# A change to a kernel

A Trainium2 kernel in raw Bass. Each change is traced through the code before it is run; then its result is given, and at the end why.

## The inputs

From the reference program:

~~~python
D_MODEL = 2048
BATCH = 1
SEQ = 256
DEPTH = 1
N_MIXERS = 4
HEAD_DIM = 128
N_HEADS = D_MODEL // HEAD_DIM
Q_BLOCK = 128
EPS = 1e-6
FOX_FGATE_BIAS = 2.0
MLA_Q_RANK = 512
MLA_KV_RANK = 512
MLA_NOPE = 128
MLA_ROPE = 64
MLA_V = 128
ROPE_THETA = 10000.0
SGU_CHUNK = 128
SGU_WIDTH = D_MODEL
SGU_GROUP_DIM = 128
SGU_GROUPS = SGU_WIDTH // SGU_GROUP_DIM
D_FF = 5632
CONV_WIDTH = 3
CHUNK = 64
HG_HEADS = 8
HG_DK = 128
HG_DV = 128
HG_WIDTH = HG_HEADS * HG_DV
AT_HEADS = 16
AT_DH = 64
AT_WIDTH = AT_HEADS * AT_DH
LEFT_CHUNKS = 8
BAND = (LEFT_CHUNKS + 1) * CHUNK
REL_CLIP = 256
N_REL = 2 * REL_CLIP + 1
D_FF_2 = 4 * D_MODEL
N_BRANCH = 2
D_IN = 4 * HG_WIDTH + 3 * AT_WIDTH + N_BRANCH * D_MODEL
SPLIT_POINTS = (HG_WIDTH, 2 * HG_WIDTH, 3 * HG_WIDTH, 4 * HG_WIDTH,
                4 * HG_WIDTH + AT_WIDTH, 4 * HG_WIDTH + 2 * AT_WIDTH, 4 * HG_WIDTH + 3 * AT_WIDTH)
_drawn_inputs = setup_inputs
def setup_inputs(seed=0):
    out = dict(first_inputs(seed))
    for name, value in second_inputs(seed + 1).items():
        if name != "x":
            out[name + "_2"] = value
    return out
def setup_inputs(seed=0):
    import zlib
    import numpy as np
    out = dict(_drawn_inputs(seed))
    spreads = {}
    factors = {'ffn_conv_b': 7.111,
     'hg_norm_w_2': 25.502,
     'rel_bias_2': 24.554,
     'norm_mix_w_2': 6.469,
     'norm_mlp_w_2': 16.437,
     'norm_final_w_2': 7.393}
    for name, (base, spread) in spreads.items():
        noise = np.random.default_rng([zlib.crc32(name.encode()), seed]).standard_normal(out[name].shape)
        drawn = base * np.exp(spread * noise) if base else spread * noise
        out[name] = __import__('jax').numpy.asarray(drawn.astype(out[name].dtype))
    for name, factor in factors.items():
        out[name] = (out[name] * factor).astype(out[name].dtype)
    return out
~~~

## The kernel

This version passes the check below. Parts that the changes do not touch are left out, as marked.

~~~python
from contextlib import ExitStack
import numpy as np
import concourse.bass as bass
from concourse import mybir
ALU = mybir.AluOpType
ACT = mybir.ActivationFunctionType
AX_X, AX_XY = mybir.AxisListType.X, mybir.AxisListType.XY
F32 = mybir.dt.float32
F32R = mybir.dt.float32r
U8 = mybir.dt.uint8
P = 128
T = 256
TT = T // P
D = 2048
KT = D // P
EPS = 1e-6
BIG = 1e30
CW = 512
JT = CW // P
# ... lines 20 to 22 left out
SPC = KT // SLOT_K
NCH = D // CW
FOX_H = 16
GROUPS = FOX_H // JT
D_FF = 5632
FFN1 = D_FF // CW
# ... lines 29 to 31 left out
AT_D = 64
# ... lines 33 to 68 left out
def build_program(nc, a, out):
    with ExitStack() as ctx:
# ... lines 71 to 78 left out
        B_hi, B_lo = sb("B_hi", [P, KT, T], F32R), sb("B_lo", [P, KT, T], F32R)
# ... lines 80 to 89 left out
        scratch = sb("scratch", [P, 15, 1024])
        ident = const[:, C_ID:C_ID + P]
        def unit(k):
            return scratch[:, k, :]
# ... lines 94 to 110 left out
        acc = ctx.enter_context(nc.psum_tensor("acc", [P, 8, CW], F32))
# ... lines 112 to 114 left out
        turn_ps = acc[:, 4:6, :].rearrange("p b c -> p (b c)")
# ... lines 116 to 132 left out
        turned, turn_act, turn_dve = sem("turned"), sem("turn_act"), sem("turn_dve")
# ... lines 134 to 137 left out
        z2_out, merged_out, res2_out = sem("z2_out"), sem("merged_out"), sem("res2_out")
# ... lines 139 to 145 left out
        qk_block, qk_sent, qk_back, qk_kept = sem("qk_block"), sem("qk_sent"), sem("qk_back"), sem("qk_kept")
        half_block, half_sent, half_back, half_scaled = (
            sem("half_block"), sem("half_sent"), sem("half_back"), sem("half_scaled"))
        cum_out, gate_in, bias_made = sem("cum_out"), [sem(f"gate_in{g}") for g in range(GROUPS)], sem("bias_made")
# ... lines 150 to 152 left out
        gate_sig, gated = sem("gate_sig"), sem("gated")
        zeroed, filled = sem("zeroed"), sem("filled")
        lv_ready, lv_done, lv_kept = sem("lv_ready"), sem("lv_done"), sem("lv_kept")
        hg_mixed, hg_square, hg_sums, hg_rstd, hg_normed = (
            sem("hg_mixed"), sem("hg_square"), sem("hg_sums"), sem("hg_rstd"), sem("hg_normed"))
# ... lines 158 to 166 left out
        R2 = R1 + rounds(3 * GROUPS * SPC)
        R3 = R2 + rounds(NCH * SPC)
        B3 = rounds(2 * SPC + NCH * JT // SLOT_K)
        R4 = R3 + FFN1 * B3
# ... lines 171 to 175 left out
        R_END = R7 + FFN2 * B7
        F1 = rounds(3 * SPC)
        U1 = rounds(2 * SPC)
        U2 = rounds(SPC)
# ... lines 180 to 186 stand in the diff
                + [(c, k) for c in (2, 3) for k in range(8)])
        OUT1_END = [14, 16, 24, 32]
        RES1_AT = [20, 23, 30]
        GATE_COL = [4 * HG_W + 3 * AT_W + k * CW for k in range(8)]
# ... lines 191 to 201 stand in the diff
                if 0 <= p - b - 4 <= 3 * LEVELS and (p - b - 4) % 3 == 0:
# ... lines 203 to 209 stand in the diff
            steps = []
            for g, b in enumerate(AT_AT):
                for j in range(8):
                    for kind, at in (("mix", 2 * j + 5), ("turn_p", 2 * j + 3), ("score", 2 * j + 1)):
# ... lines 214 to 225 left out
        stage_q, stage_k = unit(0), unit(1)
        v_sb, sq_sb = unit(2), unit(3)
        qT, kT = unit(4)[:, 0:T], unit(4)[:, T:2 * T]
        cum = unit(5)[0:FOX_H, 0:T]
        logf = unit(5)[:, 2 * T:2 * T + TT * FOX_H].rearrange("p (t c) -> p t c", t=TT)
        until = unit(5)[:, 3 * T:4 * T]
        fw_raw = unit(6)[:, 0:256]
        f_lin = unit(6)[0:2 * FOX_H, 320:320 + T]
        f_logit, f_abs = unit(6)[:, 256:288], unit(6)[:, 288:320]
        fw = C_hi[:, 0:2, :].rearrange("p j t -> p (j t)").rearrange("p (k n) -> p k n", k=KT)
        fw_hi, fw_lo = fw[:, :, 0:FOX_H], fw[:, :, FOX_H:2 * FOX_H]
        gates = scratch[:, 9:15, :].rearrange("p u c -> p (u c)").rearrange("p (h b c) -> p h b c", h=FOX_H, b=3)
        level_rows = unit(7)
        qk_rows = nc.dram_tensor("qk_rows", (2, P, 1024), F32, kind="Internal").ap()
        fox_x, fox_q, fox_k = unit(6), unit(8), unit(5)
        at_x, at_q, at_k = (unit(1), unit(0)), unit(13), unit(14)
        cum_rows = nc.dram_tensor("cum_rows", (FOX_H, 3, P), F32, kind="Internal").ap()
        prob = unit(7)[:, 0:768].rearrange("p (b c) -> p b c", b=2)
        tabs = unit(8)[:, 0:5 * P].rearrange("p (k c) -> p k c", k=5)
        mix_rows = unit(8)[0:KT, 5 * P:6 * P]
        g_T, u_T, s_T = unit(1), unit(2), unit(3)
        up_q, up_x, up_t, up_f = unit(0), unit(5), unit(6), unit(7)
        up_rows = nc.dram_tensor("up_rows", (P, 1024), F32, kind="Internal").ap()
        v_pad = scratch[:, 2:4, :].rearrange("p t (h d) -> p t h d", d=P)
        biased = scratch[:, 4:6, :].rearrange("p u c -> p (u c)").rearrange("p (h t) -> p h t", t=T)
        rel_rows = scratch[:, 11:13, :].rearrange("p u c -> p (u c)").rearrange("p (h t) -> p h t", t=T)
        q2T, k2T = unit(6)[:, 0:T], unit(6)[:, T:3 * T].rearrange("p (u t) -> p u t", u=2)
        h_q, h_k, run, rest = unit(4), unit(5), unit(6), unit(7)
        h_v, h_g = unit(8), unit(9)
        Z = [unit(10), unit(11)]
        near, far = unit(12), unit(13)[:, 0:CW]
# ... lines 257 to 262 stand in the diff
            return u.rearrange("p (b j t q) -> p t j b q", b=4, j=JT, t=TT)[:, t]
        def of_quads(u, j):
            return u.rearrange("p (a j t q) -> p j t a q", a=4, j=JT, t=TT)[:, j]
        def block_columns(u, t):
            return u.rearrange("p (b j t q) -> p t b j q", b=4, j=JT, t=TT)[:, t]
        def tokens(u):
# ... lines 269 to 274 stand in the diff
        def _(sp):
            x = a["x"].rearrange("b (t p) d -> p (b t) d", p=P)
            def load(R, p, w, row, col, wait=True):
# ... lines 278 to 302 left out
            with sp.Fori(1, GROUPS) as g:
# ... lines 304 to 352 left out
        def _(pe):
# ... lines 354 to 369 left out
            def turn(src, n):
                pe.wait_ge(turn_act, n)
                pe.wait_ge(turn_dve, n)
                for j in range(JT):
                    for t in range(TT):
                        m = pe.transpose(turn_ps[:, j * T + t * P:j * T + (t + 1) * P], src(t, j), ident)
                m.then_inc(turned, 1)
            def halves(u):
                return lambda t, j: u[:, t * CW + j * P:t * CW + (j + 1) * P]
# ... lines 379 to 411 left out
            def first_steps(p):
# ... lines 413 to 415 left out
                if p == 1:
                    pe.wait_ge(turn_dve, TN_X + 1)
# ... lines 418 to 420 left out
                if p in (2, 4):
                    pe.wait_ge(turn_dve, TN_X + 1 + p // 2)
                if p == 4:
                    turn_tabs()
                if p == 6:
                    pe.wait_ge(turn_dve, NCH)
# ... lines 427 to 442 left out
            def cumulate():
# ... lines 444 to 446 left out
                pe.matmul(acc[0:FOX_H, 7, P:T], logf[:, 1, :], until[:, 0:P], start=False, stop=True).then_inc(cum_turned, 1)
# ... lines 448 to 495 left out
            for p, (c, k) in enumerate(OUT1):
# ... lines 497 to 499 left out
                if k == 0:
                    if c == 0:
                        pe.wait_ge(z1_first, 3 * GROUPS)
# ... lines 503 to 505 left out
                if p == 0:
                    pe.wait_ge(mixed_lo, FOX_H - JT)
                if p == 12:
                    pe.wait_ge(mixed_lo, FOX_H)
                gemm(R2, p, B_hi, B_lo, k, BK[c % 2], k == 0, k == SPC - 1, late)
            def ups1(R, i, first=False):
                for p in range(2 * SPC):
                    c, s = divmod(p, SPC)
                    if first:
                        if p == 0:
                            pe.wait_ge(res1_out, 3)
                            pe.wait_ge(turn_dve, TN_RES1 + 3)
# ... lines 518 to 520 left out
                        if p == 6:
                            pe.wait_ge(turn_dve, TN_RES1 + 4)
# ... lines 523 to 525 left out
            def downs(R, p0, banks, free, ready, steps=None, operand=(C_hi, C_lo)):
                for q in range(2 * NCH):
# ... lines 528 to 532 left out
                    if s == 0 and free[n]:
                        pe.wait_ge(*free[n])
                    gemm(R, p0 + q, *operand, s, banks[n], s == 0, s == 1)
            ups1(R3, 0, first=True)
            def pass1(R, i, banks=D1_BANKS, steps=None):
                ups1(R, i)
                downs(R, 2 * SPC, banks, [None, None, (down1_out, 4 * i - 3), (down1_out, 4 * i - 2)], (gated, i), steps)
            def last_value(q):
                if q == 2:
                    pe.wait_ge(up1_out, 2 * FFN1)
                    turn(halves(up_q), TN_VALUE)
            def down1_steps(q):
                if q >= 3 and q % 2 == 1:
                    m = (q - 3) // 2
                    pe.wait_ge(down1_out, 4 * (FFN1 - 1) + m + 1)
                    turn(chunk_of_resid(m), TN_DOWN1 + m)
            with pe.Fori(1, FFN1 - 1) as i:
                pass1(R3 + U1 + B3 * (i - 1), i)
            pass1(R4 - 2 - B3, FFN1 - 1, D1_TURN, last_value)
            downs(R4 - 2, 0, D1_LAST, [None, (down1_out, 4 * (FFN1 - 1) - 1), (down1_out, 4 * (FFN1 - 1) + 1), (down1_out, 4 * (FFN1 - 1))], (gated, FFN1),
                  down1_steps, (B_hi, B_lo))
            def level(g, k):
                n = (LEVELS + 1) * g + k
                o = turn_ps if k % 2 == 0 else pair3
                pe.wait_ge(lv_ready, n + 1)
# ... lines 558 to 565 stand in the diff
                    z = Z[k % 2]
                    for j in range(JT):
                        m = pe.matmul(o[:, j * P:(j + 1) * P], z[:, j * T:j * T + P], z[:, j * T + P:(j + 1) * T],
                                      start=True, stop=True)
                else:
                    s, t = (h_k, h_q) if k == 0 else (Z[k % 2], Z[k % 2])
# ... lines 572 to 575 left out
            def hg_mix(g):
                pe.wait_ge(lv_kept, (LEVELS + 1) * (g + 1))
                pe.wait_ge(z2_out, 4 * g + 3)
                v = halves(h_v)
# ... lines 580 to 584 left out
                    pe.matmul(o, far[:, j * P:(j + 1) * P], v(0, j), start=True, stop=False)
                    m = pe.matmul(o, near[:, (2 * j + 1) * P:(2 * j + 2) * P], v(1, j), start=False, stop=True)
                m.then_inc(hg_mixed, 1)
            def at_step(kind, g, j):
# ... lines 589 to 597 stand in the diff
                    turn_probs(n, j % 2)
                if kind == "mix":
                    pe.wait_ge(probs_kept, n + 1)
                    pe.wait_ge(z2_out, 8 + 6 * g + 3)
# ... lines 602 to 611 left out
            for p in range(Z2 * SPC):
                c, s = divmod(p, SPC)
                if p == 1:
                    pe.wait_ge(down1_out, 4 * FFN1)
                    turn(chunk_of_resid(3), TN_DOWN1 + 3)
# ... lines 617 to 633 stand in the diff
                    pe.wait_ge(down1_out, 4 * FFN1 - 2)
                if p in (0, 2, 4, 6):
                    pe.wait_ge(turn_dve, TN_DOWN1 + p // 2 + 1)
                if s == 0 and c >= 2:
                    pe.wait_ge(z2_out, c - 1)
                gemm(R4, p, A_hi, A_lo, s, BK[c % 2], s == 0, s == SPC - 1)
            H = SPC // 2
            for p in range(NCH * SPC):
                n, s = divmod(p, SPC)
                if p == 0:
                    pe.wait_ge(z2_out, Z2 - 1)
                    pe.wait_ge(turn_dve, TN_HG + 6)
                if p == H:
                    pe.wait_ge(z2_out, Z2)
                    pe.wait_ge(mixed_lo, FOX_H + AT_H // 2)
                if s % H == 0 and n:
                    pe.wait_ge(merge_read, 2 * n - 1 + s // H)
                gemm(R5, p, B_hi, B_lo, s, BK[s // H], s % H == 0, s % H == H - 1)
            for p in range(NCH * SPC):
                n, s = divmod(p, SPC)
                if p == 2:
                    pe.wait_ge(merged_out, NCH)
                    turn(halves(stage_q), TN_MERGE + NCH - 1)
                if p == 0:
                    pe.wait_ge(turn_dve, TN_MERGE + 3)
                if p == 6:
                    pe.wait_ge(turn_dve, TN_MERGE + 4)
# ... lines 661 to 666 left out
            def ups2(R, i, first=False):
                for p in range(SPC):
                    if first:
                        if p == 0:
                            pe.wait_ge(res2_out, 3)
                            pe.wait_ge(turn_dve, TN_RES2 + 3)
# ... lines 673 to 675 left out
                        if p == 6:
                            pe.wait_ge(turn_dve, TN_RES2 + 4)
# ... lines 678 to 712 left out
        def _(act):
# ... lines 714 to 741 left out
            def operand(n, hi, kt, g=None):
                act.wait_ge(turned, on_pe(n + 1))
                if g is None:
                    m = act.activation(hi[:, kt:kt + JT, :].rearrange("p k t -> p (k t)"), turn_ps, ACT.Copy)
                else:
                    for j in range(JT):
                        m = act.activation(hi[:, kt + j, :], turn_ps[:, j * T:(j + 1) * T], ACT.Copy,
                                           scale=gain[:, g + kt + j:g + kt + j + 1])
                m.then_inc(turn_act, 1)
            def operand_back(n, src, hi, kt, g=None):
                nth = BY_BLOCK.index(n)
                act.wait_ge(half_back, 64 * (nth + 1))
                if g is not None:
                    for j in range(JT):
                        v = src.rearrange("p (a j e) -> p j a e", a=4, j=JT)[:, j]
                        m = act.activation(v, v, ACT.Copy, scale=gain[:, g + kt + j:g + kt + j + 1])
                    chain.link(m)
                act.activation(in_tokens(hi[:, kt:kt + JT, :]), from_quads(src), ACT.Copy).then_inc(turn_act, 1)
# ... lines 760 to 770 left out
            def keep_mix(n, nth, dst):
                act.wait_ge(mixed, n + 1)
                act.activation(dst, acc[:, 5, 0:T].unsqueeze(1), ACT.Copy).then_inc(mixed_hi, 1)
# ... lines 774 to 777 left out
            def early_operand(j):
                return act.activation(A_hi[:, j, :], acc[:, 4 + j, 0:T], ACT.Copy,
                                      scale=gain[:, G_MIX + j:G_MIX + j + 1])
# ... lines 781 to 791 left out
            act.wait_ge(turned, 1)
            early_operand(2).then_inc(early_hi, 1)
            early_operand(3).then_inc(turn_act, 1)
# ... lines 795 to 797 left out
            def keep_tabs():
# ... lines 799 to 802 left out
                act.activation(fq_scale, gain[:, G_FQ:G_FQ + 1], ACT.Copy, scale=-float(P) ** -0.5).then_inc(tabs_kept, 1)
            def first_steps(p):
# ... lines 805 to 810 left out
                if p == 2:
                    act.dma_start(f_bias, a["b_f"].partition_broadcast(P)).then_inc(f_in, 16)
                    act.dma_start(fw_raw.rearrange("p (k n) -> p k n", k=KT),
                                  a["w1"][:, 3 * D:3 * D + FOX_H].rearrange("(k p) n -> p k n", p=P)).then_inc(f_in, 16)
# ... lines 815 to 823 left out
                if p == 9:
                    act.wait_ge(f_turned, 1)
                    act.activation(f_lin, acc[0:2 * FOX_H, 6, 0:T], ACT.Copy).then_inc(f_kept, 1)
# ... lines 827 to 848 left out
            def fox_step(kind, g, j):
                n = JT * g + j
                if kind == "turn_qk":
# ... lines 852 to 854 left out
                    act.activation(tokens(kT), of_quads(fox_k, j), ACT.Copy,
                                   scale=gain[:, G_FK:G_FK + 1]).then_inc(qk_kept, 1)
# ... lines 857 to 862 left out
            def fox_pass(R, g, first=False):
                for p in range(3 * SPC):
# ... lines 865 to 873 left out
                    if s == SPC - 1:
                        if not first:
                            act.wait_ge(*((mixed, JT * g) if c == 2 else (qk_block, 2 * g - 1 + c)))
# ... lines 877 to 899 left out
            def conv_tap(i, half, src, dst, done):
                for j in range(JT):
                    col = JT * i + j + half * (D_FF // P)
                    m = act.activation(dst[:, j * T:(j + 1) * T], src[:, j * T:(j + 1) * T], ACT.Identity,
                                       scale=conv[:, 2, bass.ds(col, 1)], bias=conv[:, 3, bass.ds(col, 1)])
                m.then_inc(done, 1)
            def gate_step(k, i):
# ... lines 907 to 914 left out
                if k == 4:
                    act.wait_ge(conv_dve, 2 * i + 1)
                    act.activation(s_T, g_T, ACT.Sigmoid).then_inc(gate_sig, 1)
            def value_step(k, i, R):
                if k == 0:
                    flatten(2 * i + 1)
                if k == 1:
                    act.wait_ge(up1_flat, 2 * i + 2)
                    if not (isinstance(i, int) and i == 0):
                        act.wait_ge(gated, i)
# ... lines 925 to 963 left out
            with act.Fori(2, FFN1 - 1) as i:
# ... lines 965 to 967 left out
            ups1(R4 - 2 - B3, FFN1 - 1, last=True)
            for q in range(2 * NCH):
                split(R4 - 4, q)
                gate_step(q + 3, FFN1 - 1)
                if q == 2:
                    act.wait_ge(gated, FFN1 - 1)
                    act.wait_ge(turned, on_pe(TN_VALUE + 1))
                    conv_tap(FFN1 - 1, 1, turn_ps, u_T, turn_act)
                if q == 5:
                    gated_value(FFN1 - 1, B_hi)
            for q in range(2 * NCH):
                split(R4 - 2, q)
                if q >= 3 and q % 2 == 1:
                    m = (q - 3) // 2
                    operand(TN_DOWN1 + m, A_hi, m * JT, G_MIX2)
                    square(2, m)
            def keep_z2(c):
                after = RING * R4 + SPC * (c + 1)
# ... lines 986 to 1002 stand in the diff
                    g, k = divmod(c - 8, 6)
# ... lines 1004 to 1010 stand in the diff
                        act.wait_ge(*((mixed, FOX_H + 8) if g else (zeroed, 1)))
                        for t in range(TT):
                            for u in range(2):
                                dst = v_pad[:, t, :, :].rearrange("p (j u) d -> p j u d", u=2)[:, :, u, u * AT_D:(u + 1) * AT_D]
                                src = acc[:, banks[t], :].rearrange("p (j u d) -> p j u d", u=2, d=AT_D)[:, :, u, :]
                                m = act.activation(dst, src, ACT.Copy, scale=rstd[:, t:t + 1])
# ... lines 1017 to 1024 stand in the diff
                        act.wait_ge(masked, FOX_H + AT_H)
                    evacuate(unit(GATE_U[c - 11 if c < 14 else c - 14]), banks, rstd, after, z2_out)
            def at_step(kind, g, j):
                n = FOX_H + 8 * g + j
                pair = FOX_H + 4 * g + j // 2
                if kind == "turn_qk":
                    act.wait_ge(qk_back, 128 * (GROUPS + g + 1))
                    act.wait_ge(scored, n)
                    act.wait_ge(zeroed, 2)
                    act.activation(tokens(q2T), of_quads(at_q, j // 2), ACT.Copy, scale=-float(AT_D) ** -0.5)
# ... lines 1035 to 1042 left out
                if kind == "mix" and j % 2 == 1:
                    keep_mix(n, pair, B_hi[:, pair - 8:pair - 7, :])
            for p in range(Z2 * SPC):
                split(R4, p)
                if p == 1:
                    operand(TN_DOWN1 + 3, A_hi, 3 * JT, G_MIX2)
                    square(2, 3)
                    act.wait_ge(rstd_ready, 3)
                step = hg_step(p)
                if step:
# ... lines 1053 to 1070 stand in the diff
                    keep_z2(p // SPC)
            for p in range(NCH * SPC):
                split(R5, p)
                n, s = divmod(p, SPC)
                if n and s == 6:
                    operand_back(TN_MERGE + n - 1, block_t, A_hi, (n - 1) * JT)
                if s == 0:
                    act.wait_ge(z2_out, Z2)
                    for k in range(2):
                        u = unit(GATE_U[n + NCH * k])
                        m = act.activation(u, u, ACT.Sigmoid)
                    m.then_inc(gate2_sig, 1)
            for p in range(NCH * SPC):
                split(R6, p)
                n, s = divmod(p, SPC)
                if p == 2:
                    operand(TN_MERGE + NCH - 1, A_hi, (NCH - 1) * JT)
# ... lines 1088 to 1090 left out
                if n and s == 6:
                    operand_back(TN_RES2 + n - 1, block_t, B_hi, (n - 1) * JT, G_MLP2)
            def up2_operand(i, hi):
                act.wait_ge(up2_back, 64 * (i + 1))
                act.activation(in_tokens(hi[:, 0:JT, :]), from_quads(block_t), ACT.Copy).then_inc(up2_hi, 1)
            def ups2(R, i, first=False, at=2):
                for p in range(SPC):
                    split(R, p)
                    if first and p == 2:
                        operand(TN_RES2 + 3, B_hi, 3 * JT, G_MLP2)
# ... lines 1101 to 1145 left out
            for t in range(TT):
# ... lines 1147 to 1150 left out
                for c in range(2):
                    v = resid[:, t, c * CW:(c + 1) * CW]
                    act.activation(v, v, ACT.Copy, scale=rstd[:, t:t + 1]).then_inc(scaled_act, 1)
        @block.vector
        def _(dve):
# ... lines 1156 to 1162 left out
            def operand(n, hi, lo, kt, g=None):
                dve.wait_ge(turn_act, n + 1)
                if g is None:
                    m = dve.tensor_tensor(flat(lo[:, kt:kt + JT, :]), turn_ps, f32(flat(hi[:, kt:kt + JT, :])), ALU.subtract)
                else:
                    for j in range(JT):
                        m = dve.scalar_tensor_tensor(
                            out=lo[:, kt + j, :], in0=turn_ps[:, j * T:(j + 1) * T],
                            scalar=gain[:, g + kt + j:g + kt + j + 1], in1=f32(hi[:, kt + j, :]),
                            op0=ALU.mult, op1=ALU.subtract)
                m.then_inc(turn_dve, 1)
            def operand_back(n, src, hi, lo, kt):
                dve.wait_ge(turn_act, n + 1)
                dve.tensor_tensor(in_tokens(lo[:, kt:kt + JT, :]), from_quads(src), f32(in_tokens(hi[:, kt:kt + JT, :])),
                                  ALU.subtract).then_inc(turn_dve, 1)
            def half_blocks(n, x, src, ready):
                nth = BY_BLOCK.index(n)
                dve.wait_ge(*ready)
                if nth:
                    dve.wait_ge(half_sent, 16 * nth)
                for t in range(TT):
                    m = dve.transpose(block_columns(x, t), src(t).rearrange("p (j b q) -> p b j q", j=JT, b=4))
                m.then_inc(half_block, 1)
# ... lines 1186 to 1189 left out
            def sum_squares(k):
                dve.wait_ge(squares, NCH * (k + 1))
                dve.tensor_reduce(ssum, ssq.rearrange("p (t c) -> p t c", t=TT), AX_X, ALU.add).then_inc(sums, 1)
            def add_chunk(c, banks, after, done):
                dve.wait_ge(slot_done, after)
                v = resid[:, :, c * CW:(c + 1) * CW]
                dve.tensor_tensor(v, v, acc[:, banks[0]:banks[1] + 1, :], ALU.add).then_inc(done, 1)
            def heads_of(u):
                return u.rearrange("p (h d) -> p h d", d=P)
            def mask_scores(n, buf, added):
                dve.wait_ge(scored, n + 1)
                dve.memset(wait_slot, 0.0)
                for t in range(TT):
                    v = slice(t * P, t * P + (t + 1) * P)
                    m = dve.tensor_tensor_reduce(
                        out=prob[:, buf, v], in0=acc[:, 6, v], in1=added(t),
                        scale=1.0, scalar=3e38, op0=ALU.add, op1=ALU.min,
# ... lines 1207 to 1214 left out
            def keep_mix(nth, hi, lo):
                dve.wait_ge(mixed_hi, nth + 1)
                dve.tensor_tensor(lo, acc[:, 5, 0:T].unsqueeze(1), f32(hi), ALU.subtract).then_inc(mixed_lo, 1)
            def early_operand(j):
                dve.wait_ge(*((early_hi, j + 1) if j < 3 else (turn_act, 1)))
# ... lines 1220 to 1231 left out
            early_operand(3).then_inc(turn_dve, 1)
# ... lines 1233 to 1235 left out
            def first_steps(p):
# ... lines 1237 to 1274 left out
                if p == 2 * SPC:
                    dve.wait_ge(const_in, 16)
                    dve.wait_ge(cum_turned, 1)
                    dve.tensor_copy(cum, acc[0:FOX_H, 7, 0:T]).then_inc(cum_kept, 1)
            def blocked_heads(u):
                return u.rearrange("p (b m q) -> p b m q", b=4, m=2 * JT)
            def head_squares(u, nth):
                dve.wait_ge(z1_out, nth)
                chain.link(dve.scalar_tensor_tensor(out=sq_sb, in0=u, scalar=1.0 / P, in1=u,
                                                    op0=ALU.mult, op1=ALU.mult))
                dve.tensor_reduce(head_ss, sq_sb.rearrange("p (b m q) -> p m b q", b=4, m=2 * JT), AX_XY,
                                  ALU.add).then_inc(head_sums, 1)
            def head_norm(u, nth):
                dve.wait_ge(head_rstd, nth)
                dve.tensor_tensor(blocked_heads(u), blocked_heads(u),
                                  head_rs.unsqueeze(1).unsqueeze(3).to_broadcast([P, 4, 2 * JT, 32]),
                                  ALU.mult).then_inc(head_normed, 1)
            def qk_blocks(x, u, nth):
                dve.transpose(x, u).then_inc(qk_block, 1)
# ... lines 1294 to 1370 left out
            def value_step(k, i):
# ... lines 1372 to 1376 left out
                if k == 4:
                    dve.wait_ge(conv_dve, 2 * i + 2)
                    dve.tensor_tensor(u_T, u_T, g_T, ALU.mult).then_inc(product, 1)
                if k == 5:
                    gated_low(i, C_hi, C_lo)
            def gated_low(i, hi, lo):
                dve.wait_ge(gated_hi, i + 1)
                dve.tensor_tensor(flat(lo[:, 0:JT, :]), u_T, f32(flat(hi[:, 0:JT, :])), ALU.subtract).then_inc(gated, 1)
# ... lines 1385 to 1411 left out
            def last_steps(q):
                gate_step(q + 3, FFN1 - 1)
                if q == 3:
                    dve.wait_ge(turn_act, TN_VALUE + 1)
                    chain.link(conv_taps(FFN1 - 1, 1, 1, turn_ps, u_T))
                    conv_taps(FFN1 - 1, 1, 2, turn_ps, u_T).then_inc(turn_dve, 1)
                if q == 4:
                    dve.wait_ge(turn_dve, TN_VALUE + 1)
                    dve.tensor_tensor(u_T, u_T, g_T, ALU.mult).then_inc(product, 1)
# ... lines 1421 to 1439 left out
            def make_level(g, k):
# ... lines 1441 to 1446 left out
                dve.tensor_tensor(z[:, :, 1, :], q[:, :, 1, :], r[:, :, 1, :], ALU.mult).then_inc(lv_ready, 1)
                if k < LEVELS:
                    shape = [P, 1024 // (2 * h), h]
                    chain.link(dve.tensor_tensor(e[:, :, 0, :], e[:, :, 0, :], r[:, :, 1, h - 1:h].to_broadcast(shape),
                                                 ALU.mult))
                    chain.link(dve.tensor_tensor(r[:, :, 1, :], r[:, :, 1, :], r[:, :, 0, h - 1:h].to_broadcast(shape),
                                                 ALU.mult))
            def keep_level(g, k):
                n = (LEVELS + 1) * g + k
                dve.wait_ge(lv_done, n + 1)
                if k == 0 and g:
                    dve.wait_ge(hg_mixed, g)
                if n:
                    dve.wait_ge(lv_kept, n)
                o = turn_ps if k % 2 == 0 else pair3
# ... lines 1462 to 1466 left out
            for p in range(Z2 * SPC):
                split(R4, p)
                if p == 1:
                    operand(TN_DOWN1 + 3, A_hi, A_lo, 3 * JT, G_MIX2)
                    sum_squares(2)
                    dve.wait_ge(hg_gain_in, 16)
                    dve.wait_ge(levels_made, 1)
                    dve.wait_ge(filled, 5)
                step = hg_step(p)
# ... lines 1476 to 1495 stand in the diff
                    if kind == "level":
                        if 1 <= k < LEVELS:
                            make_level(g, k + 1)
                        keep_level(g, k)
                    if kind == "mix":
                        dve.wait_ge(hg_square, g + 1)
                        dve.tensor_reduce(head_ss, heads_of(unit(14)), AX_X, ALU.add).then_inc(hg_sums, 1)
                for g, b in enumerate(HG_AT):
                    if p == b + 32:
                        dve.wait_ge(hg_rstd, g + 1)
                        dve.wait_ge(hg_gated, g + 1)
# ... lines 1507 to 1514 stand in the diff
                        dve.tensor_tensor(heads_of(h_g), heads_of(h_g),
                                          hg_gain[:, :].unsqueeze(1).to_broadcast([P, 2 * JT, P]),
                                          ALU.mult).then_inc(hg_gated, 1)
                for g, at in enumerate((AT_AT[0] - 1, AT_AT[0] + 24)):
# ... lines 1519 to 1524 left out
                for g, c in enumerate((8, 14)):
                    for k in range(2):
                        if p == SPC * (c + k + 1) + 1:
                            nth = 2 * (GROUPS + g) + k
                            dve.wait_ge(z2_out, c + k + 1)
                            qk_blocks(at_x[k], (stage_q, stage_k)[k], nth + 1)
                for kind, g, j in at_steps(p):
                    if kind == "score":
                        mask_scores(FOX_H + 8 * g + j, j % 2, lambda t: biased[:, j, (1 - t) * P:2 * P])
                    if kind == "mix" and j % 2 == 1:
                        k = 8 + 4 * g + j // 2
                        keep_mix(8 + k, B_hi[:, k:k + 1, :], B_lo[:, k:k + 1, :])
            H = SPC // 2
            for p in range(NCH * SPC):
                split(R5, p)
                n, s = divmod(p, SPC)
                if n and s == 0:
                    half_blocks(TN_MERGE + n - 1, block_x, lambda t: stage_q[:, t * CW:(t + 1) * CW], (merged_out, n))
                if n and s == 6:
                    operand_back(TN_MERGE + n - 1, block_t, A_hi, A_lo, (n - 1) * JT)
                if s % H == H - 1:
# ... lines 1546 to 1548 left out
                    if k == 0 and n:
                        dve.wait_ge(half_block, BY_BLOCK.index(TN_MERGE + n - 1) + 1)
                    g3 = unit(GATE_U[n + NCH * k]).rearrange("p (t c) -> p t c", t=TT)
                    dve.tensor_tensor((stage_q, stage_k)[k].rearrange("p (t c) -> p t c", t=TT), g3,
                                      acc[:, 2 * k:2 * k + 2, :], ALU.mult).then_inc(merge_read, 1)
                    if k == 1:
                        dve.wait_ge(merge_read, 2 * n + 2)
                        dve.tensor_tensor(stage_q, stage_q, stage_k, ALU.add).then_inc(merged_out, 1)
# ... lines 1557 to 1571 left out
            def ups2(R, i, first=False, at=2):
# ... lines 1573 to 1580 left out
                dve.tensor_tensor(block_q, block_q, block_q, ALU.mult).then_inc(up2_squared, 1)
                dve.wait_ge(up2_squared, i + 1)
                dve.wait_ge(*((half_sent, 16 * len(BY_BLOCK)) if first else (up2_sent, 16 * i)))
# ... lines 1584 to 1594 left out
            def gain_chunk(c):
                dve.wait_ge(squares, NCH * 4 + c + 1)
                v = slice(c * CW, (c + 1) * CW)
                dve.tensor_tensor(resid[:, :, v], resid[:, :, v], gain_out[:, v].unsqueeze(1).to_broadcast([P, TT, CW]),
                                  ALU.mult).then_inc(gained, 1)
            def add_tile(t, c):
                dve.wait_ge(tile_done, 2 * t + c - 1)
                v = resid[:, t, c * CW:(c + 1) * CW]
                dve.tensor_tensor(v, v, acc[:, D2_LAST[c][t], :], ALU.add).then_inc(last_added, 1)
            def gain_tile(t):
                dve.wait_ge(last_squared, 2 * t + 1)
                v = slice(2 * CW, 3 * CW)
                dve.tensor_tensor(resid[:, t, v], resid[:, t, v], gain_out[:, v], ALU.mult).then_inc(gained, 1)
            def finish_tile(t):
                dve.wait_ge(last_squared, 2 * t + 2)
                dve.tensor_reduce(ssum[:, t:t + 1], final_ssq[:, t, :], AX_X, ALU.add).then_inc(sums, 1)
# ... lines 1611 to 1613 left out
                dve.tensor_scalar(v, v, rstd[:, t:t + 1], None, ALU.mult).then_inc(scaled_dve, 1)
                v = resid[:, t, 3 * CW:4 * CW]
                dve.scalar_tensor_tensor(out=v, in0=v, scalar=rstd[:, t:t + 1], in1=gain_out[:, 3 * CW:4 * CW],
                                         op0=ALU.mult, op1=ALU.mult).then_inc(scaled_dve, 1)
# ... lines 1618 to 1634 left out
        def _(pool):
# ... lines 1636 to 1647 left out
            def head_norm(nth):
                pool.wait_ge(head_sums, nth + 1)
                if nth:
                    pool.wait_ge(head_normed, nth)
                inverse_root(head_rs, head_ss, 2 * JT, head_rstd)
            qk_by_quad = qk_rows.rearrange("k (a p) (b e) -> k b p a e", a=4, b=4)
            def send_blocks(nth, x):
                pool.wait_ge(qk_block, nth + 1)
                if nth > 1:
                    pool.wait_ge(qk_back, 64 * (nth - 1))
                pool.dma_start(qk_rows[nth % 2], x).then_inc(qk_sent, 16)
            def bring_blocks(nth, kept, dst):
                pool.wait_ge(qk_sent, 16 * (nth + 1))
                if kept:
                    pool.wait_ge(qk_kept, kept)
                for b in range(4):
                    pool.dma_start(dst[32 * b:32 * (b + 1), :].rearrange("p (a e) -> p a e", a=4),
                                   qk_by_quad[nth % 2, b]).then_inc(qk_back, 16)
            norm(0)
            for g in range(GROUPS):
                for k in range(2):
                    head_norm(2 * g + k)
                    send_blocks(2 * g + k, fox_x)
                    if g == 0 and k == 1:
                        pool.wait_ge(level_in, 16)
                        pool.tensor_copy(levels[:, :, :].rearrange("p l t -> p (l t)"), level_rows).then_inc(levels_made, 1)
                    if g == 0 and k == 1:
# ... lines 1675 to 1686 stand in the diff
                    pool.dma_start(dst[32 * b:32 * (b + 1), :].rearrange("p (a e) -> p a e", a=4),
                                   half_by_quad[b]).then_inc(half_back, 16)
            for m in range(NCH - 1):
                half_trip(TN_RES1 + m, res1_x, res1_t[m], (turn_dve, TN_RES1 + m - 1) if m == 2 else (qk_kept, FOX_H))
            norm(1)
            pool.wait_ge(masked, FOX_H)
            pool.memset(near, 0.0).then_inc(filled, 1)
            up_by_quad = up_rows.rearrange("(a p) (b e) -> b p a e", a=4, b=4)
            for n in range(2 * FFN1 - 1):
# ... lines 1696 to 1698 left out
                pool.dma_start(up_rows, up_x).then_inc(up1_sent, 16)
                pool.wait_ge(up1_sent, 16 * (n + 1))
                if n:
                    pool.wait_ge(up1_flat, n)
# ... lines 1703 to 1729 stand in the diff
            for k in range(2):
                send_blocks(2 * GROUPS + 2 + k, at_x[k])
                bring_blocks(2 * GROUPS + 2 + k, FOX_H + AT_H // 4, (at_q, at_k)[k])
            for n in range(NCH - 1):
                half_trip(TN_MERGE + n, block_x, block_t,
                          (turn_dve, TN_MERGE + n) if n else (mixed, FOX_H + AT_H))
            pool.wait_ge(merged_out, NCH)
            pool.dma_start(gain_out, a["gain_out"].partition_broadcast(P)).then_inc(gain_in, 16)
            for n in range(NCH - 1):
                half_trip(TN_RES2 + n, block_x, block_t, (turn_dve, TN_RES2 + n - 1 if n else TN_MERGE + 3))
            norm(3)
            rows_by_quad = half_by_quad
            for i in range(FFN2):
# ... lines 1743 to 1745 left out
                else:
                    pool.wait_ge(half_back, 64 * len(BY_BLOCK))
                pool.dma_start(turn_rows, block_x).then_inc(up2_sent, 16)
                pool.wait_ge(up2_sent, 16 * (i + 1))
                pool.wait_ge(*((up2_lo, i) if i else (turn_dve, TN_RES2 + 3)))
# ... lines 1751 to 1786 left out
~~~

## The check

Each version is built for the chip and then run in the instruction-level simulator with its race detector on. The run must end, and the outputs must be finite and agree with the reference within bounds. A version can fail by a data race, a semaphore race, a deadlock, NaN or inf, wrong values, a read of memory that it has not written, or a refusal by the build. The simulator fills memory that was never written with NaN and refuses most reads of bytes that still belong to an earlier tile.

## Change 1, to the kernel above

~~~diff
--- before.py
+++ after.py
@@ -180,7 +180,9 @@
         TN_X, TN_RES1, TN_VALUE, TN_DOWN1 = 0, 4, 8, 9
         TN_HG = TN_DOWN1 + 4
         TN_MERGE, TN_RES2, TN_FFN2 = TN_HG + 6, TN_HG + 10, TN_HG + 14
-        BY_BLOCK = [TN_RES1 + m for m in range(3)] + [TN_MERGE + n for n in range(3)] + [TN_RES2 + n for n in range(3)]
+        def tn_hg(g, k):
+            return TN_HG + (g * 2 + k if k < 2 else 4 + g)
+        BY_BLOCK = [TN_RES1 + m for m in range(3)] + [TN_HG + n for n in range(6)] + [TN_MERGE + n for n in range(3)] + [TN_RES2 + n for n in range(3)]
         def on_pe(n):
             return n - sum(m < n for m in BY_BLOCK)
         OUT1 = ([(0, k) for k in range(6)] + [(1, k) for k in range(6)] + [(0, 6), (0, 7), (1, 6), (1, 7)]
@@ -191,11 +193,11 @@
         Z2_COL = ([k * HG_W + g * CW for g in range(2) for k in range(4)]
                   + [4 * HG_W + k * AT_W for k in range(3)] + GATE_COL[:3]
                   + [4 * HG_W + k * AT_W + CW for k in range(3)] + GATE_COL[3:])
-        HG_AT = [18, 54]
-        AT_AT = [93, 137]
+        HG_AT, HG_Q = [21, 56], [15, 54]
+        AT_AT = [95, 139]
         def hg_step(p):
             for g, b in enumerate(HG_AT):
-                if p == b:
+                if p == HG_Q[g]:
                     return g, "turn_q", 0
                 if p == b + 2:
                     return g, "turn_f", 0
@@ -203,7 +205,7 @@
                     return g, "level", (p - b - 4) // 3
                 if p == b + 31:
                     return g, "mix", 0
-                if p == b + 34:
+                if p == b + 43:
                     return g, "turn_y", 0
             return None
         def at_steps(p):
@@ -257,6 +259,8 @@
         GATE_U = [8, 9, 10, 11, 12, 13, 14, 4]
         block_q, block_x, block_t = unit(0), unit(2), unit(3)
         turn_rows = nc.dram_tensor("turn_rows", (P, 1024), F32, kind="Internal").ap()
+        hg_x, hg_t = unit(2), unit(3)
+        y_x, y_t = unit(11), (unit(13), unit(10))
         res1_x, res1_t = unit(6), (unit(5), unit(8), unit(5))
         gain_out = scratch[:, 4:6, :].rearrange("p u c -> p (u c)")
         def by_block(u, t):
@@ -269,6 +273,8 @@
             return u.rearrange("p (t a q) -> p t a q", t=TT, a=4)
         def from_quads(u):
             return u.rearrange("p (a m q) -> p m a q", a=4, m=JT * TT)
+        def as_quads(u):
+            return u.rearrange("p (m a q) -> p m a q", m=JT * TT, a=4)
         def in_tokens(v):
             return v.rearrange("p k (t a q) -> p (k t) a q", t=TT, a=4)
         @block.sync
@@ -558,8 +564,7 @@
                 if k >= 2:
                     pe.wait_ge(lv_kept, n - 1)
                 elif k == 0:
-                    pe.wait_ge(turn_dve, TN_HG + 3 * g + 2)
-                    pe.wait_ge(turn_act, TN_HG + 3 * g + 2)
+                    pe.wait_ge(turn_dve, tn_hg(g, 1) + 1)
                 elif g:
                     pe.wait_ge(hg_normed, g)
                 if k == LEVELS:
@@ -589,9 +594,6 @@
                 n = FOX_H + 8 * g + j
                 pair = FOX_H + 4 * g + j // 2
                 if kind == "score":
-                    if n == FOX_H:
-                        pe.wait_ge(turn_dve, TN_HG + 6)
-                        pe.wait_ge(turn_act, TN_HG + 6)
                     pe.wait_ge(qk_kept, pair + 1)
                     scores(n, q2T, k2T[:, j % 2, :])
                 if kind == "turn_p":
@@ -617,17 +619,10 @@
                 step = hg_step(p)
                 if step:
                     g, kind, k = step
-                    if kind in ("turn_q", "turn_f"):
-                        f = kind == "turn_f"
-                        pe.wait_ge(z2_out, 4 * g + 1 + f)
-                        turn(halves(stage_k if f else stage_q), TN_HG + 3 * g + f)
                     if kind == "level":
                         level(g, k)
                     if kind == "mix":
                         hg_mix(g)
-                    if kind == "turn_y":
-                        pe.wait_ge(hg_normed, g + 1)
-                        turn(halves(Z[0]), TN_HG + 3 * g + 2)
                 for kind, g, j in at_steps(p):
                     at_step(kind, g, j)
                 if p == 0:
@@ -986,17 +981,15 @@
                 banks = BK[c % 2]
                 if c < 8:
                     g, k = divmod(c, 4)
-                    if k == 0 and g:
-                        act.wait_ge(turned, on_pe(TN_HG + 1))
-                    if k == 1 and g:
-                        act.wait_ge(turned, on_pe(TN_HG + 2))
+                    if k < 2 and g:
+                        act.wait_ge(half_block, BY_BLOCK.index(tn_hg(0, k)) + 1)
                     if k == 2 and g:
                         act.wait_ge(hg_mixed, 1)
                     if k == 3 and g:
                         act.wait_ge(hg_normed, 1)
                     evacuate((stage_q, stage_k, h_v, h_g)[k], banks, rstd, after, z2_out)
                     if k == 3:
-                        act.wait_ge(turn_dve, TN_HG + 3 * g + 2)
+                        act.wait_ge(turn_dve, tn_hg(g, 1) + 1)
                         act.wait_ge(z2_out, c + 1)
                         act.activation(unit(14), h_g, ACT.Sigmoid).then_inc(hg_sig, 1)
                 elif 8 <= c < 11 or 14 <= c < 17:
@@ -1004,7 +997,7 @@
                     if k == 1 or k == 0 and g:
                         act.wait_ge(qk_sent, 16 * (2 * GROUPS + 2 * g + k))
                     if k < 2:
-                        act.wait_ge(*((qk_block, 2 * GROUPS + 1 + k) if g else (turned, on_pe(TN_HG + 5))))
+                        act.wait_ge(*((qk_block, 2 * GROUPS + 1 + k) if g else (half_block, BY_BLOCK.index(tn_hg(1, 1)) + 1)))
                         evacuate((stage_q, stage_k)[k], banks, rstd, after, z2_out, blocks=True)
                     else:
                         act.wait_ge(slot_done, after)
@@ -1017,8 +1010,9 @@
                         m.then_inc(z2_out, 1)
                 else:
                     if c == 11:
-                        act.wait_ge(turned, on_pe(TN_HG + 6))
                         act.wait_ge(hg_normed, 2)
+                    if c == 13:
+                        act.wait_ge(turn_dve, TN_HG + 6)
                     if c == 17:
                         act.wait_ge(bias_made, 2)
                     if c == 21:
@@ -1053,18 +1047,18 @@
                     g, kind, k = step
                     if kind in ("turn_q", "turn_f"):
                         f = kind == "turn_f"
-                        act.wait_ge(turned, on_pe(TN_HG + 3 * g + f + 1))
-                        act.wait_ge(turn_dve, TN_HG + 3 * g + f)
+                        act.wait_ge(half_back, 64 * (BY_BLOCK.index(tn_hg(g, f)) + 1))
+                        act.wait_ge(turn_dve, tn_hg(g, f))
                         if g:
                             act.wait_ge(hg_gated, g)
                             act.wait_ge(hg_sums, g)
-                        act.activation(unit(14), turn_ps, ACT.Sigmoid).then_inc(turn_act, 1)
+                        act.activation(as_quads(unit(14)), from_quads(hg_t), ACT.Sigmoid).then_inc(turn_act, 1)
                     if kind == "mix":
                         act.wait_ge(hg_mixed, g + 1)
                         act.wait_ge(hg_gated, g + 1)
                         act.activation(unit(14), pair3, ACT.Square, scale=P ** -0.5).then_inc(hg_square, 1)
                     if kind == "turn_y":
-                        operand(TN_HG + 3 * g + 2, B_hi, g * JT)
+                        operand_back(tn_hg(g, 2), y_t[g], B_hi, g * JT)
                 for kind, g, j in at_steps(p):
                     at_step(kind, g, j)
                 if p % SPC == SPC - 1:
@@ -1476,20 +1470,21 @@
                 if step:
                     g, kind, k = step
                     if kind == "turn_q":
-                        dve.wait_ge(turn_act, TN_HG + 3 * g + 1)
+                        dve.wait_ge(turn_act, tn_hg(g, 0) + 1)
                         if g:
                             dve.wait_ge(lv_done, LEVELS + 1)
-                        dve.scalar_tensor_tensor(out=h_q, in0=turn_ps, scalar=float(P) ** -0.5, in1=unit(14),
-                                                 op0=ALU.mult, op1=ALU.mult).then_inc(turn_dve, 1)
+                        dve.tensor_tensor(as_quads(h_q), from_quads(hg_t), as_quads(unit(14)),
+                                          ALU.mult).then_inc(turn_dve, 1)
                     if kind == "turn_f":
-                        dve.wait_ge(turn_act, TN_HG + 3 * g + 2)
+                        dve.wait_ge(turn_act, tn_hg(g, 1) + 1)
                         for j in range(JT):
                             h = g * JT + j
                             v = slice(j * T, (j + 1) * T)
                             m = dve.tensor_scalar(run[:, v], unit(14)[:, v], one_lb[:, h:h + 1], lbnd[:, h:h + 1],
                                                   ALU.mult, ALU.add)
                         chain.link(m)
-                        dve.tensor_scalar(h_k, run, -1.0, 1.0, ALU.mult, ALU.add).then_inc(turn_dve, 1)
+                        scale = float(P) ** -0.5
+                        dve.tensor_scalar(h_k, run, -scale, scale, ALU.mult, ALU.add).then_inc(turn_dve, 1)
                         dve.memset(rest, 1.0).then_inc(lv_ready, 1)
                         dve.wait_ge(lv_ready, (LEVELS + 1) * g + 1)
                         make_level(g, 1)
@@ -1507,8 +1502,14 @@
                         chain.link(dve.tensor_tensor(heads_of(Z[0]), heads_of(pair3),
                                                      head_rs.unsqueeze(2).to_broadcast([P, 2 * JT, P]), ALU.mult))
                         dve.tensor_tensor(Z[0], Z[0], h_g, ALU.mult).then_inc(hg_normed, 1)
-                    if p == b + 34:
-                        operand(TN_HG + 3 * g + 2, B_hi, B_lo, g * JT)
+                    if p == b + 33:
+                        half_blocks(tn_hg(g, 2), y_x, lambda t: Z[0][:, t * CW:(t + 1) * CW], (hg_normed, g + 1))
+                    if p == b + 43:
+                        operand_back(tn_hg(g, 2), y_t[g], B_hi, B_lo, g * JT)
+                    for k in range(2):
+                        if p == SPC * (4 * g + k + 1) + 1:
+                            u = (stage_q, stage_k)[k]
+                            half_blocks(tn_hg(g, k), hg_x, lambda t: u[:, t * CW:(t + 1) * CW], (z2_out, 4 * g + k + 1))
                     if p == 4 * SPC * (g + 1):
                         dve.wait_ge(hg_sig, g + 1)
                         chain.link(dve.tensor_tensor(h_g, h_g, unit(14), ALU.mult))
@@ -1675,12 +1676,17 @@
                         pool.wait_ge(cum_out, 32)
                     bring_blocks(2 * g + k, JT * g, (fox_q, fox_k)[k])
             half_by_quad = turn_rows.rearrange("(a p) (b e) -> b p a e", a=4, b=4)
-            def half_trip(n, x, dst, free):
+            def half_send(n, x):
                 nth = BY_BLOCK.index(n)
                 pool.wait_ge(half_block, nth + 1)
                 if nth:
                     pool.wait_ge(half_back, 64 * nth)
                 pool.dma_start(turn_rows, x).then_inc(half_sent, 16)
+            def half_trip(n, x, dst, free):
+                half_send(n, x)
+                half_bring(n, dst, free)
+            def half_bring(n, dst, free):
+                nth = BY_BLOCK.index(n)
                 pool.wait_ge(half_sent, 16 * (nth + 1))
                 pool.wait_ge(*free)
                 for b in range(4):
@@ -1703,27 +1709,35 @@
                 for b in range(4):
                     pool.dma_start(up_t[32 * b:32 * (b + 1), :].rearrange("p (a e) -> p a e", a=4),
                                    up_by_quad[b]).then_inc(up1_back, 16)
-            pool.wait_ge(gated, FFN1)
-            pool.memset(scratch[:, 2:4, :], 0.0).then_inc(zeroed, 1)
             norm(2)
             def load_bias(g):
                 rel = a["rel"]
                 src = bass.AP(tensor=rel.tensor, offset=rel[8 * g:8 * g + 1, REL - P + 1:REL - P + 2].offset,
                               ap=[[1, P], [2 * REL + 1, 8], [1, T]])
                 pool.dma_start(rel_rows, src).then_inc(bias_in[g], 16)
-            for g in range(2):
+            def head_root(g):
                 pool.wait_ge(hg_sums, g + 1)
                 inverse_root(head_rs, head_ss, 2 * JT, hg_rstd)
-                if g == 0:
-                    pool.wait_ge(hg_normed, 1)
-                    for k in range(2):
-                        send_blocks(2 * GROUPS + k, at_x[k])
+            half_trip(tn_hg(0, 0), hg_x, hg_t, (gated, FFN1))
+            half_trip(tn_hg(0, 1), hg_x, hg_t, (turn_dve, tn_hg(0, 0) + 1))
+            half_trip(tn_hg(1, 0), hg_x, hg_t, (turn_act, tn_hg(0, 1) + 1))
+            half_send(tn_hg(1, 1), hg_x)
+            head_root(0)
+            half_bring(tn_hg(1, 1), hg_t, (turn_dve, tn_hg(1, 0) + 1))
+            half_trip(tn_hg(0, 2), y_x, y_t[0], (hg_mixed, 1))
+            pool.wait_ge(turn_dve, tn_hg(1, 1) + 1)
+            pool.memset(scratch[:, 2:4, :], 0.0).then_inc(zeroed, 1)
+            for k in range(2):
+                send_blocks(2 * GROUPS + k, at_x[k])
+            head_root(1)
+            half_send(tn_hg(1, 2), y_x)
             pool.wait_ge(lv_ready, 2 * (LEVELS + 1))
             pool.wait_ge(lv_done, 2 * (LEVELS + 1))
             pool.memset(unit(6)[:, T:3 * T], 0.0).then_inc(zeroed, 1)
             pool.wait_ge(hg_mixed, 2)
             for k in range(2):
                 bring_blocks(2 * GROUPS + k, 0, (at_q, at_k)[k])
+            half_bring(tn_hg(1, 2), y_t[1], (hg_mixed, 2))
             load_bias(0)
             pool.wait_ge(bias_made, 1)
             load_bias(1)
~~~

### Trace

1. Hunks in order.
   - `tn_hg`, `BY_BLOCK`: six HG indices move from PE turns to DMA block trips; `on_pe` shrinks by six for later indices.
   - Schedule: HG_AT 21/56, HG_Q 15/54, AT_AT 95/139, `turn_y` at b+43.
   - New names: `hg_x`/`hg_t` = units 2/3, `y_x` = unit 11, `y_t` = units 13/10, view `as_quads`.
   - PE: the HG turns and their waits are removed; in `level`, the k=0 branch waits only `turn_dve`.
   - ACT: evacuation waits move to `half_block`; the sigmoid reads `hg_t`; y goes through `operand_back`.
   - DVE: `h_q` comes from `hg_t`, the scale moves to `h_k`, and new `half_blocks` calls are added.
   - Pool: `half_send`/`half_bring` are split out, and the order of trips, memset, roots and sends is new.

2. Indices. TN_HG = 4+1+4+4 = 13. `tn_hg` gives q0=13, f0=14, q1=15, f1=16, y0=17, y1=18. SPC is 8 (k runs 0..7 in `OUT1`).
   - DVE and ACT meet them at p = 15, 23, 54, 58, 64, 99, so `turn_act` and `turn_dve` rise 14..19 in index order.
   - The `BY_BLOCK` places are 3..8. DVE calls `half_blocks` at p = 9, 17, 41, 49, 54, 89, and Pool's trips follow the same order. The counts agree.
   - Do two `hg_step` kinds meet at one p? At p=64, g=0 gives `turn_y`; for g=1, p-b-4 = 4, not a multiple of 3. No clash.

3. Layout. `from_quads` views (a m q) as m,a,q with m=8, a=4, q=32; `as_quads` views (m a q) the same way. Both hold 1024 elements, and m=(j,t) matches the old `turn_ps` order j*T+t*P. The operands are SBUF and legal. `h_k` is now P^-0.5·(1-run) and `h_q` is unscaled. Each printed score multiplies one k factor by one q factor, so the product keeps its scale.

4. First trip, q0. ACT evacuates c=0 at p=7. DVE p=9 waits `z2_out` 1 and writes unit 2. Pool waits `half_block` 4 and `half_back` 192, sends, then waits `(gated, FFN1)` before writing unit 3. `gated` 11 is raised by DVE after its last read of `u_T`; `s_T` is consumed before that. ACT p=15 waits `half_back` 256. No cycle: Pool needs only DVE p=9.
   - f0's bring waits `turn_dve` 14, after DVE read q0 from unit 3. q1's bring waits `turn_act` 15, the only reader of f0 in unit 3. Both close.

5. Staging reuse. c=4 into `stage_q` waits `half_block` 4, and c=5 into `stage_k` waits 5: the DVE reads are done. For c=8 and c=9 the g=0 wait is `half_block` 7, DVE's p=49 read of f1. `hg_x` reuse is held by `half_sent, 16 * nth` inside `half_blocks`.

6. Middle stretch for deadlock. Pool sends f1 (`half_block` 7, p=49), then `head_root(0)` waits `hg_sums` 1 (p=52). DVE p=53 waits `hg_rstd` 1, raised there. DVE p=54 waits `turn_act` 16, from ACT's `half_back` 384, already brought. Then Pool brings f1 on `turn_dve` 16. No wait cycle.

7. y0 uses `y_x` = unit 11, which is also `Z[1]`: `Z = [unit(10), unit(11)]`. At p=54 `half_blocks(tn_hg(0, 2), y_x, ...)` writes unit 11. The g=0 levels that used it are done, since `keep_level` waits `lv_done`. Pool then runs `half_trip(tn_hg(0, 2), y_x, y_t[0], (hg_mixed, 1))`, whose send is `pool.dma_start(turn_rows, x).then_inc(half_sent, 16)`, reading unit 11 and bringing `half_sent` to 128.
   Who next writes unit 11? DVE p=58, `turn_f` for g=1, calls `make_level(g, 1)`. PE reads level 1 from `Z[k % 2]` = `Z[1]`, so the z written there is unit 11. What holds that write until the send has read?

8. The waits before that write: `turn_act` 17; ACT's waits for it are `half_back` 448, `turn_dve` 16, `hg_gated` 1 and `hg_sums` 1; then DVE's own `lv_ready` 10.
   - `half_back` 448 is f1's bring (place 6). Pool's y0 send waits `half_back` 64*7 = 448 too, so one event releases both the send and the chain to the DVE write. Neither waits for the other.
   - DVE's p=54 call waits `half_sent` 112, f1's send. The next `half_sent` wait on DVE is 128, in y1's `half_blocks` at p=89, thirty-one steps late.
   - The opening lines of `make_level` are left out, but the diff does not touch them, and before the change `Z[1]` was no DMA source. A printed wait on y0's send before that write does not exist.
   The Trainium skill's DMA page says that landed data is known only by the completion semaphore at its full count, so issue by Pool orders nothing against DVE. The read of unit 11 and its overwrite are unordered.

9. In time, the overwrite follows one sigmoid, four slices, `h_k` and a memset, while the send carries a fixed cost near 2 µs. The data may often survive, but no semaphore makes it so.

10. Other places.
    - `y_t[0]` = unit 13 overlaps `far` and `at_q`: the bring waits `hg_mixed` 1; DVE reads it at p=64, before the g=1 `far` keep at p=84 (with LEVELS = 8); Pool's `at_q` bring waits `hg_mixed` 2. Ordered.
    - The memset of units 2-3 waits `turn_dve` 17, past f1's use of `hg_t`.
    - y1 into unit 10 waits `half_block` 9, after DVE read `Z[0]`; c=13's evacuation waits `turn_dve` 19.
    - c=17's evacuation of unit 11 waits `bias_made` 2, behind Pool's y1 bring.
    - unit 14 at p=54 waits `hg_gated` 1 and `hg_sums` 1. Closed.
    - PE `level(1, 0)` overwrites `turn_ps` after `hg_mix(0)` waited `lv_kept` 9. Closed.

11. Counts, layout and wait order hold, and no cycle appears. The single fault is the y0 send from unit 11 against `make_level(1, 1)` writing `Z[1]`, unordered on every schedule by the printed lines. A hidden wait that happened to cover it is the only way out. The forecast is a data race.

Verdict before the run: it fails with a data race (chance of passing: 13 in 100).

### Result

The version failed with a data race.

~~~text
RaceCondition: Single-core race (core 0)
WRITE(scratch) without proper synchronization with prior op READ(scratch) that updates half_sent to 128, but this WRITE only waited on half_sent >= 112. The prior op is SDMA packets on SWDGE queue 0 (qPoolDynamic) engines 0,1,2,3,4,5,6,7,8,9,10,11,12,13,14,15 (#180 on engine 0).
Prior Instruction I-13970 :  PL DMACopy wait:S[half_back]>=448 out=[dt.float32@turn_rows_set:[[1024, 128], [1, 1024]]] in=[dt.float32@scratch_set+11264:[[15360, 128], [1, 1024]]] queue=qPoolDynamic mode=Copy oob_is_err=True cce_op=AluOpType.bypass single_packet=False ant_dge_precooked=False  update:S[half_sent]+=16
Current Instruction I-12604 : DVE TensorTensor wait:S[lv_ready]>=10 out=[dt.float32@scratch_set+11264:[[15360, 128], [2, 512]]] in=[dt.float32@scratch_set+5120:[[15360, 128], [2, 512]], dt.float32@scratch_set+7168:[[15360, 128], [2, 512]]] op=AluOpType.mult 
~~~

## Trying a fix

Steps 7 and 8 found it. I-13970 is Pool's y0 send from unit 11, offset 11264, raising `half_sent` to 128; I-12604 is the write of `Z[1]` in `make_level(1, 1)`, which had only 112. DVE must wait for 128 before that write.

~~~diff
--- before.py
+++ after.py
@@ -1488,4 +1488,6 @@
                         dve.memset(rest, 1.0).then_inc(lv_ready, 1)
                         dve.wait_ge(lv_ready, (LEVELS + 1) * g + 1)
+                        if g:
+                            dve.wait_ge(half_sent, 16 * (BY_BLOCK.index(tn_hg(g - 1, 2)) + 1))
                         make_level(g, 1)
                     if kind == "level":
~~~

The place of y0 is 7, so the wait is for 128, the full count of the send that reads unit 11. Pool releases that send after `half_block` 8 and `half_back` 448, both of which need DVE only up to p=54, so no cycle arises at p=58. The next increment, to 144, comes after Pool has itself waited for 128. Other reuses of units 2, 3, 10 and 13 look ordered; left-out lines are the remaining risk. Chance of passing: 84 in 100.

The patched version passed the check.

The run confirms that a wait for `half_sent` 128 before `make_level(1, 1)` closes the race, and that it brings no deadlock; the patched version was not run on a chip. The patch cures the fault and keeps the whole change. It gives up the overlap of y0's send with the g=1 level work on DVE, though h_k and `turn_dve` 17 still come before the wait. The printed lines show no other place to mend.

## Why change 1 failed

The message reports a write over a DMA's source that had waited only for an earlier count. The deciding rule is that an engine's write over a DMA's source must be ordered after that DMA's completion, for example by a wait for its full count or for an event that itself comes after it. The Trainium skill's DMA page agrees that the full count is the ordering available. An earlier event that releases both the reader and the overwriter orders neither against the other.

Before the change these lines needed no such wait: `Z[1]` was no DMA source, and `keep_level` waits `lv_done` for PE's reads.

A chip could also send overwritten data: the overwrite does not wait for the send. No chip run shows it.

The trace in hindsight. Steps 7 and 8 decided it and hold: unit 11 under two names, a common release, and a send whose completion DVE awaited too late.

The result settles step 8's open doubt: the left-out opening of `make_level` holds no covering wait. LEVELS = 8 in step 10 is confirmed by `lv_ready>=10`, since (LEVELS + 1)·1 + 1 = 10.

Step 3's scale argument and step 10's c=17 ordering rested partly on left-out lines; the patched version keeps both and passed. Step 9's remark that the data may often survive was not tested.

To carry over. When a new DMA stages data in a scratch unit that already has another name, find that name's next writer and check that an engine's write there is ordered after the send's full completion count, for example by a wait for that count or for a later event that depends on it. An earlier event that also releases the send is not enough.
